# A change to a kernel

A Trainium2 kernel in Tile. Each change is traced through the code before it is run; then its result is given, and at the end why.

## The inputs

From the reference program:

~~~python
D_MODEL = 1024
BATCH = 1
SEQ = 1024
DEPTH = 1
GRID_W = 64
CTX_LEN = 256
D_MIX = D_MODEL
RET_DIM = 64
RET_WIDTH = D_MIX // 2
RET_HEADS = RET_WIDTH // RET_DIM
RWKV_DIM = 64
RWKV_WIDTH = D_MIX - RET_WIDTH
RWKV_HEADS = RWKV_WIDTH // RWKV_DIM
DECAY_LORA = 64
ICLR_LORA = 64
GATE_LORA = 128
CHUNK = 128
CONV_W = 3
N_EXPERTS = 16
EC_CAPACITY = 2
D_EXPERT = D_MODEL
ROPE_BASE = 10000.0
NORM_EPS = 1e-6
RWKV_GN_EPS = 64e-5
RET_COLS = 5 * RET_WIDTH
RWKV_SPLITS = (RWKV_WIDTH, RWKV_WIDTH, RWKV_WIDTH, DECAY_LORA, DECAY_LORA, ICLR_LORA, GATE_LORA, GATE_LORA)
RWKV_COLS = sum(RWKV_SPLITS)
D_IN = RET_COLS + RWKV_COLS
CHUNK_2 = 64
Q_BLOCK = 128
MAX_STREAM_OFFSET = 65536
LRU_WIDTH = D_MODEL
LRU_BLOCKS = 8
CONV_WIDTH = 4
LRU_C = 8.0
ATTN_HEADS = 8
ATTN_HEAD_DIM = D_MODEL // (2 * ATTN_HEADS)
ATTN_V_DIM = 2 * ATTN_HEAD_DIM
ATTN_QK_WIDTH = ATTN_HEADS * 2 * ATTN_HEAD_DIM
ATTN_WIDTH = ATTN_HEADS * ATTN_V_DIM
ROPE_THETA = 500000.0
MEM_TOKENS = 256
TOP_K = 2
def setup_inputs(seed=0):
    out = dict(first_inputs(seed))
    for name, value in second_inputs(seed + 1).items():
        if name != "x":
            out[name + "_2"] = value
    return out
def setup_inputs(seed=0):
    import zlib
    import numpy as np
    out = dict(_drawn_inputs(seed))
    spreads = {}
    factors = {'lru_ba_2': 24.692,
     'lru_bx_2': 8.0,
     'q_norm_2': 3.174,
     'k_norm_2': 3.111,
     'lambda_q1_2': 8.0,
     'lambda_k1_2': 8.0,
     'subln_2': 3.581,
     'norm_cx_2': 6.627,
     'norm_mem_2': 5.928,
     'cq_norm_2': 8.0,
     'ck_norm_2': 8.0,
     'b_group_2': 30.192,
     'b_router_2': 37.12,
     'lambda_q2_2': 8.0,
     'lambda_k2_2': 8.0,
     'norm_ffn_2': 8.0}
    for name, (base, spread) in spreads.items():
        noise = np.random.default_rng([zlib.crc32(name.encode()), seed]).standard_normal(out[name].shape)
        drawn = base * np.exp(spread * noise) if base else spread * noise
        out[name] = __import__('jax').numpy.asarray(drawn.astype(out[name].dtype))
    for name, factor in factors.items():
        out[name] = (out[name] * factor).astype(out[name].dtype)
    return out
~~~

## The kernel

This version passes the check below. Parts that the changes do not touch are left out, as marked.

~~~python
import math
from contextlib import ExitStack
import numpy as np
import concourse.bass as bass
import concourse.tile as tile
from concourse import mybir
from concourse._compat import with_exitstack
F32 = mybir.dt.float32
F32R = mybir.dt.float32r
BF16 = mybir.dt.bfloat16
I32 = mybir.dt.int32
U32 = mybir.dt.uint32
# ... lines 13 to 15 left out
PSUM = bass.MemoryType.PSUM
DRAM = bass.MemoryType.DRAM
P = 128
D = 1024
# ... lines 20 to 48 left out
class Weights:
    def __init__(self, E, pool, name, width, kper, raw_bufs, hl_bufs, raw_pool=None):
        self.E, self.pool, self.name = E, pool, name
# ... lines 52 to 55 left out
    def piece(self, src, ncols, k0, nk):
        E, nc = self.E, self.E.nc
# ... lines 58 to 60 left out
        raw = self.raw_pool.tile([P, w], F32, tag=f"{self.name}_raw", bufs=self.raw_bufs, name=f"{self.name}_raw{i}")
        hi = self.pool.tile([P, w], F32R, tag=f"{self.name}_hi", bufs=self.hl_bufs, name=f"{self.name}_hi{i}")
        lo = self.pool.tile([P, w], F32R, tag=f"{self.name}_lo", bufs=self.hl_bufs, name=f"{self.name}_lo{i}")
# ... lines 64 to 75 left out
    def full(self, src, ncols, nk=KD, kper=None):
        out = []
        kper = kper or self.kper
        for k0 in range(0, nk, kper):
            hi, lo = self.piece(src, ncols, k0, min(kper, nk - k0))
# ... lines 81 to 92 left out
    nc.gpsimd.tensor_tensor(r, t, E.mhalf.to_broadcast([P, n]), op=OP.pow)
    return r
def row_norm(E, pool, x, name, sq_bufs=None):
# ... lines 96 to 103 left out
    E.const = ctx.enter_context(tc.tile_pool(name="const", bufs=1))
    E.misc = ctx.enter_context(tc.tile_pool(name="misc", bufs=2))
    E.dram = ctx.enter_context(tc.tile_pool(name="dscratch", bufs=1, space=DRAM))
    E.ident = E.const.tile([P, P], F32, name="ident")
    nc.sync.dma_start(E.ident, consts["ident"])
    E.mhalf = E.const.tile([P, 1], F32, name="mhalf")
    nc.vector.memset(E.mhalf, -0.5)
    E.ones_row = E.const.tile([1, P], F32, name="ones_row")
    nc.vector.memset(E.ones_row, 1.0)
    E.ones_col = E.const.tile([P, 1], F32, name="ones_col")
    nc.vector.memset(E.ones_col, 1.0)
def phase_mod(E, A):
    nc, tc = E.nc, E.tc
    E.mod = E.const.tile([P, KD, 2], F32, name="modcols")
    E.s1 = E.const.tile([P, KD, 2], F32, name="s1")
    E.cs = E.const.tile([P, 2, KD], F32, name="cs")
    c2 = load_cols(E, "c2", [A.b_mod[0, 0:2 * D].rearrange("(r p) -> r p", p=P),
                             A.norm_gains[0, 0].rearrange("(r p) -> r p", p=P)])
    with tc.tile_pool(name="modp", bufs=1) as pool, tc.tile_pool(name="modps", bufs=1, space=PSUM) as pp:
# ... lines 123 to 139 left out
        tp = E.ps_small.tile([P, 512], F32, tag="sm", name="modtp")
# ... lines 141 to 149 left out
    E.bcd = E.dram.tile([4, D], F32, name="bcd")
# ... lines 151 to 182 left out
def phase_h(E, A):
    nc, tc = E.nc, E.tc
    E.hTh = E.hpool.tile([P, KD, TA], F32R, name="hTh")
    E.hTl = E.hpool.tile([P, KD, TA], F32R, name="hTl")
    with tc.tile_pool(name="php", bufs=3, side="right") as pool, tc.tile_pool(name="phps", bufs=3, space=PSUM, side="right") as pp:
        for g0, gn in ((0, 4), (4, 4), (8, 2)):
# ... lines 189 to 196 left out
            for k in range(KD):
                ps = pp.tile([P, 512], F32, tag="tp", name=f"htp{g0}_{k}")
# ... lines 199 to 208 left out
                hi, lo = (a[:, k, g0 * P:g0 * P + n] for a in (E.hTh, E.hTl))
# ... lines 210 to 214 left out
def phase_in(E, A):
# ... lines 216 to 230 left out
    E.FA = [[dt(f"FA{p}{d}", [P, NC, 2, C]) for d in range(2)] for p in range(NPAIR)]
    E.FB = [[dt(f"FB{p}{d}", [P, NC, 2, C]) for d in range(2)] for p in range(NPAIR)]
    E.VC = [dt(f"VC{p}", [TA, P]) for p in range(NPAIR)]
    E.BV = [dt(f"BV{p}", [P, T]) for p in range(NPAIR)]
    E.Ld = [dt(f"Ld{g}", [64, C, C]) for g in range(5)]
    E.SGd = [dt(f"SGd{d}", [P, T]) for d in range(2)]
    Ud = [dt(f"Ud{m}", [P, TA + 4]) for m in range(16)]
    E.RD = {n: dt(f"RD{n}", [TA if n in "kv" else T, 512]) for n in "qkvfb"}
    E.PT = E.rwk.tile([P, NPAIR, 2, NC], F32, name="PT")
    with ExitStack() as st:
        wp = st.enter_context(tc.tile_pool(name="inW", bufs=1))
        ep = st.enter_context(tc.tile_pool(name="inE", bufs=3))
        up = st.enter_context(tc.tile_pool(name="inU", bufs=1))
        tp = st.enter_context(tc.tile_pool(name="inT", bufs=1))
        rp = st.enter_context(tc.tile_pool(name="inR", bufs=1))
        pp = st.enter_context(tc.tile_pool(name="inP", bufs=4, space=PSUM))
# ... lines 247 to 318 left out
        def prep(p, bi):
# ... lines 320 to 324 left out
            tl = lambda tag, bufs=1: tp.tile([P, 512], F32, tag=tag, bufs=bufs, name=f"{tag}_{nm}")
# ... lines 326 to 430 left out
        def tri(g):
            B = 32
# ... lines 433 to 446 left out
            lo, hi = slice(0, B), slice(B, C)
# ... lines 448 to 521 left out
def phase_chain(E, A):
    nc, tc = E.nc, E.tc
    G = 4
    E.Yd = E.dram.tile([P, NPAIR, 2, 16, C], F32, name="Yd")
    with ExitStack() as st:
        ld = st.enter_context(tc.tile_pool(name="chL", bufs=2))
        wk = st.enter_context(tc.tile_pool(name="chW", bufs=2))
# ... lines 529 to 549 left out
        for p in range(NPAIR):
            S = wk.tile([P, 2, 2, C], F32, tag="ST", bufs=3, name=f"S0_{p}")
            nc.gpsimd.memset(S, 0.0)
            for g in range(5):
# ... lines 554 to 557 left out
                for d in range(2):
# ... lines 559 to 623 left out
                    r1, r2 = (0, 32) if d == 0 else (32, 0)
                    for c in range(G):
                        for h in range(2):
                            b = 64 * h
                            N = UT[:, c, h, 128 * h:128 * h + 64]
                            nc.tensor.matmul(px[b + r2:b + r2 + 32, c, 0:32], N[b + r1:b + r1 + 32, r2:r2 + 32],
                                             TD[b + r1:b + r1 + 32, c, r2:r2 + 32], start=True, stop=True)
                    X = wk.tile([P, G, 32], F32, tag="Xm", name=f"X_{nm}")
                    for h in range(2):
                        b = 64 * h + r2
                        nc.vector.tensor_copy(X[b:b + 32], px[b:b + 32, :, 0:32])
                    for c in range(G):
                        for h in range(2):
                            b = 64 * h
                            nc.tensor.matmul(px[b + r1:b + r1 + 32, c, 64:96], X[b + r2:b + r2 + 32, c, :],
                                             TD[b + r2:b + r2 + 32, c, r2:r2 + 32], start=True, stop=True)
                    for h in range(2):
                        b = 64 * h + r1
                        nc.vector.tensor_copy(TD[b:b + 32, :, r2:r2 + 32], px[b:b + 32, :, 64:96])
# ... lines 643 to 670 left out
                for i in range(G):
                    pc = ps_ch.tile([P, 2, 2, C], F32, tag="ch", name=f"pc{g}{p}{i}")
                    for d in range(2):
                        c = i if d == 0 else G - 1 - i
                        if not lat:
                            for h in range(2):
                                hs = slice(64 * h, 64 * h + 64)
                                nc.tensor.matmul(pc[hs, d, h, :], GQs[d][hs, c, hs], S[hs, d, h, :], start=True, stop=False)
# ... lines 679 to 682 left out
                        nc.tensor.matmul(pc[:, d].rearrange("p h v -> p (h v)"), GQs[d][:, c, :],
                                         S[:, d].rearrange("p h v -> p (h v)"), start=True, stop=False)
# ... lines 685 to 688 left out
                    S = wk.tile([P, 2, 2, C], F32, tag="ST", bufs=3, name=f"S{g}{p}{i}")
                    if lat:
                        for d, ci in ((0, cf + i), (1, cb + G - 1 - i)):
                            nc.vector.tensor_mul(S[:, d], pc[:, d], PT4[:, p, ci, d, :].unsqueeze(2).to_broadcast([P, 2, C]))
                    else:
                        nc.gpsimd.memset(S, 0.0)
                        for d, ci in ((0, cf + i), (1, cb + G - 1 - i)):
                            for h in range(2):
                                hs = slice(64 * h, 64 * h + 64)
                                nc.vector.tensor_scalar(S[hs, d, h], pc[hs, d, h], E.PT[hs, p, d, ci:ci + 1], None, op0=OP.mult)
# ... lines 699 to 709 left out
    tp = E.rst.enter_context(tc.tile_pool(name="reT", bufs=2, side="right"))
# ... lines 711 to 726 left out
def phase_retention(E, A, tabs, others):
    nc, tc = E.nc, E.tc
    E.LatD = E.dram.tile([T, 512], F32, name="LatD")
    kp, tp, pr_, rope, dmask, qdec, vdec, cdec, qTs, kvs = tabs
# ... lines 731 to 738 left out
    for hh in range(2):
        c0 = hh * 256
        cols = slice(c0, c0 + 256)
        kty = kp.tile([P, 8 * 8 * C], F32, tag="kty", name=f"kt{hh}")
        kt = kty[:, :10 * 4 * C].rearrange("p (t h d) -> p t h d", t=10, h=4)
        kT = kp.tile([P, 8, 2, P], F32, tag="kT", name=f"kT{hh}")
        vt = kp.tile([P, 10, 4, C], F32, tag="vt", name=f"vt{hh}")
        nc.gpsimd.dma_start(kt.rearrange("p t h d -> p t (h d)"), E.RD["k"][:, cols].rearrange("(t p) f -> p t f", p=P))
        nc.gpsimd.dma_start(vt.rearrange("p t h d -> p t (h d)"), E.RD["v"][:, cols].rearrange("(t p) f -> p t f", p=P))
        for t in range(0, 8, 2):
            do_rope(kt[:, t:t + 2], t, 2, f"k{hh}_{t}")
            pk = bank(f"kTp{hh}_{t}")
# ... lines 751 to 755 left out
        KV = kp.tile([P, 2, 10, 2, C], F32, tag="KV", name=f"KV{hh}")
        for t in (8, 0, 2, 4, 6):
            vfb = tp.tile([P, 2, 4, 2, C], F32, tag="vfb", bufs=1, name=f"vfb{hh}_{t}")
            for d in range(2):
                nc.gpsimd.tensor_mul(vfb[:, :, :, d, :], vt[:, t:t + 2],
                                     vdec[:, 4 * hh:4 * hh + 4, d].unsqueeze(1).unsqueeze(3).to_broadcast([P, 2, 4, C]))
            pk = bank(f"KVp{hh}_{t}")
# ... lines 763 to 769 left out
        for d, order in ((0, (8, 9, 0, 1, 2, 3, 4, 5, 6)), (1, (9, 8, 7, 6, 5, 4, 3, 2, 1))):
            for j in range(2):
                for t0, t1 in zip(order, order[1:]):
                    nc.vector.scalar_tensor_tensor(KV[:, j, t1, d, :], KV[:, j, t0, d, :],
                                                   cdec[:, 2 * hh + j:2 * hh + j + 1], KV[:, j, t1, d, :],
                                                   op0=OP.mult, op1=OP.add)
        yt = kp.tile([P, 8 * 8 * C], F32, tag="kty", name=f"Y{hh}")
        Y = yt.rearrange("p (t h d v) -> p t h d v", t=8, h=4, d=2)
        for t in range(8):
            q = tp.tile([P, 1, 4, C], F32, tag="q", name=f"q{hh}_{t}s")
            nc.gpsimd.dma_start(q.rearrange("p o h d -> p (o h d)"), E.RD["q"][t * P:(t + 1) * P, cols])
            do_rope(q, t, 1, f"q{hh}_{t}")
            pk = bank(f"qTp{hh}_{t}")
# ... lines 783 to 785 left out
            qd = tp.tile([P, 2, 2, P], F32, tag="qd", name=f"qd{hh}_{t}")
# ... lines 787 to 793 left out
            for d in range(2):
                nc.vector.tensor_mul(qd[:, d], pkv, qdec[:, 2 * hh:2 * hh + 2, d])
            psc = bank(f"rs{hh}_{t}")
# ... lines 797 to 800 left out
            pm = tp.tile([P, 2, 2, 2, P], F32, tag="pm", bufs=1, name=f"pm{hh}_{t}")
            for j in range(2):
                for h in range(2):
                    nc.vector.tensor_mul(pm[:, j, h], sv[:, j, h].unsqueeze(1).to_broadcast([P, 2, P]),
                                         dmask[:, 4 * hh + 2 * j + h])
            yb = bank(f"y_{hh}_{t}")
# ... lines 807 to 813 left out
            sq = tp.tile([P, 8, C], F32, tag="ysq", bufs=1, name=f"ysq{hh}_{t}")
            yv = Y[:, t].rearrange("p h d v -> p (h d) v")
            nc.scalar.activation(sq, yv, AF.Square)
            ss = tp.tile([P, 8], F32, tag="yss", name=f"yss{hh}_{t}")
            nc.vector.tensor_reduce(ss, sq, axis=AX.X, op=OP.add)
            r = rstd_col(E, tp, ss, 8, 1.0 / C, 1e-6, f"yr{hh}_{t}")
            nc.vector.tensor_mul(yv, yv, r.unsqueeze(2).to_broadcast([P, 8, C]))
            g = tp.tile([P, 2, 4, C], F32, tag="gs", name=f"gs{hh}_{t}")
# ... lines 822 to 828 left out
            if t % 2:
                others.pop(0)()
def phase_out(E, A):
    nc, tc = E.nc, E.tc
    with ExitStack() as st:
        pt = st.enter_context(tc.tile_pool(name="ouP", bufs=2, space=PSUM))
        cst = st.enter_context(tc.tile_pool(name="gnC", bufs=1, side="right"))
        tp = st.enter_context(tc.tile_pool(name="gnT", bufs=2, side="right"))
        pg = st.enter_context(tc.tile_pool(name="gnP", bufs=2, space=PSUM))
        lp = st.enter_context(tc.tile_pool(name="ouL", bufs=2, side="right"))
        wp = st.enter_context(tc.tile_pool(name="ouW", bufs=1))
        py = st.enter_context(tc.tile_pool(name="gnY", bufs=1, space=PSUM))
        to = st.enter_context(tc.tile_pool(name="ouT", bufs=2))
        po = st.enter_context(tc.tile_pool(name="ouO", bufs=2, space=PSUM))
        rp = st.enter_context(tc.tile_pool(name="ouG", bufs=1))
# ... lines 844 to 856 left out
        lps = pt.tile([P, 4, P], F32, tag="tr", name="lnps")
# ... lines 858 to 860 left out
        def gates(blk):
# ... lines 862 to 864 left out
            for i in range(2):
# ... lines 866 to 868 left out
                ps = pt.tile([P, 4, P], F32, tag="tr", name=f"ltp{t}")
# ... lines 870 to 924 left out
        for k in range(KD):
            raw = wp.tile([P, D], F32, tag="raw", bufs=3, name=f"woraw{k}")
            hi = wp.tile([P, D], F32R, name=f"wohi{k}")
            lo = wp.tile([P, D], F32R, name=f"wolo{k}")
            if k < 4:
                nc.sync.dma_start(raw, wo[k * P:(k + 1) * P])
            else:
                h, q = k % 2, (k - 4) // 2 * 2
                for a in range(2):
                    nc.sync.dma_start(raw[64 * a:64 * a + 64], rw[q + a, h])
            nc.scalar.copy(hi, raw)
            nc.gpsimd.tensor_sub(lo, raw, hi)
            wts.append((hi, lo))
        g1 = bc_row(E, rp, 0, "g1row")
        s2r = bc_row(E, rp, 1, "s2row")
        sh2 = bc_row(E, rp, 2, "sh2row")
        wr = rp.tile([P, KD, 16], F32, name="wrouter")
        nc.sync.dma_start(wr, A.w_router[0].rearrange("(k p) e -> p k e", p=P))
        lg = rp.tile([P, 8, 16], F32, name="routlg")
        lp32 = rp.tile([P, 8, 32], F32, name="routp")
        nc.vector.memset(lp32, 0.0)
        def route(t, h2):
            hT = to.tile([P, KD, P], F32, tag="hT", bufs=1, name=f"h2T{t}")
            for q in range(2):
                ps = pt.tile([P, 4, P], F32, tag="tr", name=f"h2p{t}{q}")
# ... lines 950 to 952 left out
            pl = pt.tile([P, 16], F32, tag="tr", name=f"rl{t}")
# ... lines 954 to 957 left out
        for blk in range(4):
            if blk < 3:
                lT.append(gates(blk + 1))
            lTh, lTl = lT[blk]
            for t in (2 * blk, 2 * blk + 1):
# ... lines 963 to 982 left out
                pend.append((t, h2))
                if t:
                    route(*pend.pop(0))
        route(*pend.pop(0))
# ... lines 987 to 998 left out
def phase_topk(E, tp, pp):
# ... lines 1000 to 1025 left out
    ps = pp.tile([P, 2, 16], F32, name="tkps")
# ... lines 1027 to 1030 left out
def transpose_split(E, pt, x, hi, lo, name, nk=KD):
    nc = E.nc
    for q in range(0, nk, 4):
        ps = pt.tile([P, 4, P], F32, tag="tr", name=f"{name}p{q}")
        for j in range(4):
            nc.tensor.transpose(ps[:, j], x[:, (q + j) * P:(q + j + 1) * P], E.ident)
        split_hl(E, ps, hi[:, q:q + 4], lo[:, q:q + 4])
def phase_moe1(E, A):
    nc, tc = E.nc, E.tc
    with ExitStack() as st:
        wp = st.enter_context(tc.tile_pool(name="m1W", bufs=1, side="right"))
        xp = st.enter_context(tc.tile_pool(name="m1X", bufs=2, side="right"))
        tp = st.enter_context(tc.tile_pool(name="m1T", bufs=2))
        pt = st.enter_context(tc.tile_pool(name="m1P", bufs=2, space=PSUM))
# ... lines 1045 to 1047 left out
        def piece(src):
            i = cnt[0]
            cnt[0] += 1
            raw = wp.tile([P, 2, D], F32, tag="raw", bufs=10, name=f"m1r{i}")
            hi = wp.tile([P, 2, D], F32R, tag="hi", bufs=3, name=f"m1h{i}")
            lo = wp.tile([P, 2, D], F32R, tag="lo", bufs=3, name=f"m1l{i}")
            nc.sync.dma_start(raw, src.rearrange("(k p) f -> p k f", p=P))
            nc.scalar.copy(hi, raw)
            (nc.gpsimd if i < 3 else nc.vector).tensor_sub(lo, raw, hi)
            return hi, lo
        def gather(e):
            xg = xp.tile([P, D], F32, tag="xg", bufs=3, name=f"xg{e}")
            nc.gpsimd.indirect_dma_start(out=xg, out_offset=None, in_=E.h2d,
                                         in_offset=bass.IndirectOffsetOnAxis(ap=E.idx[:, e:e + 1], axis=0))
            return xg
        def down(e, hT):
            ps = [pd.tile([P, 512], F32, tag=f"d{n}", name=f"dn{e}_{n}") for n in range(2)]
            for k2 in range(4):
                hi, lo = piece(A.w_down[0, e, k2 * 256:(k2 + 1) * 256])
                for j in range(2):
                    k = 2 * k2 + j
                    for n in range(2):
                        ns = slice(n * 512, (n + 1) * 512)
                        mm3(nc, ps[n], hT[0][:, k], hT[1][:, k], hi[:, j, ns], lo[:, j, ns], k == 0, k == KD - 1)
# ... lines 1072 to 1076 left out
        def xT(e, xg):
            hi = xp.tile([P, KD, P], F32R, tag="xh", name=f"xh{e}")
            lo = xp.tile([P, KD, P], F32R, tag="xl", name=f"xl{e}")
            transpose_split(E, pt, xg, hi, lo, f"xT{e}")
            return hi, lo
        pend = None
        xgs = [gather(0), gather(1)]
        cur = xT(0, xgs[0])
        for e in range(16):
            if e + 2 < 16:
                xgs.append(gather(e + 2))
# ... lines 1088 to 1097 left out
            hh = tp.tile([P, D], F32, tag="hh", name=f"hh{e}")
            for n in range(2):
                ns = slice(n * 512, (n + 1) * 512)
                nc.scalar.activation(hh[:, ns], ps[0][n], AF.Silu)
                nc.vector.tensor_mul(hh[:, ns], hh[:, ns], ps[1][n])
            if pend is not None:
                down(*pend)
            if e + 1 < 16:
                cur = xT(e + 1, xgs[e + 1])
            hi = tp.tile([P, KD, P], F32R, tag="hTh", name=f"hTh{e}")
            lo = tp.tile([P, KD, P], F32R, tag="hTl", name=f"hTl{e}")
            transpose_split(E, pt, hh, hi, lo, f"hT{e}")
            pend = (e, (hi, lo))
        down(*pend)
def phase_res2(E, A):
    nc, tc = E.nc, E.tc
    with ExitStack() as st:
        tp = st.enter_context(tc.tile_pool(name="r2T", bufs=3))
        cp = st.enter_context(tc.tile_pool(name="r2C", bufs=1))
        xp = st.enter_context(tc.tile_pool(name="r2X", bufs=3))
        pp = st.enter_context(tc.tile_pool(name="r2P", bufs=2, space=PSUM, side="right"))
# ... lines 1119 to 1136 left out
        for t in range(8):
            if t < 7:
                rows[t + 1] = residual(t + 1)
            xs.append(normed(t, rows.pop(t)))
            if t % 2:
                norm_T(E, tp, pp, xs[t - 1:], t - 1, E.hTh, E.hTl, E.c3[:, 0:8], f"r2_{t}", nc.gpsimd)
def norm_T(E, tp, pp, xs, t0, hTh, hTl, gcol, name, low=None):
    nc = E.nc
    n = len(xs) * P
    for k in range(KD):
        ps = pp.tile([P, 512], F32, tag="tp", name=f"{name}p{k}")
# ... lines 1148 to 1154 left out
        hi = hTh[:, k, t0 * P:t0 * P + n]
        nc.scalar.copy(hi, f[:, :n])
        (low or nc.vector).tensor_sub(hTl[:, k, t0 * P:t0 * P + n], f[:, :n], hi)
def col_proj(E, pp, wts, hTh, hTl, t0, n, name, nk=KD, tag="proj"):
    ps = pp.tile([P, 512], F32, tag=tag, name=name)
    for k in range(nk):
        mm3(E.nc, ps[:, :n], wts[k][0], wts[k][1], hTh[:, k, t0:t0 + n], hTl[:, k, t0:t0 + n], k == 0, k == nk - 1)
# ... lines 1162 to 1181 left out
    E.cl = pool.tile([P, 8], F32, name="cl")
    E.ncl = pool.tile([P, 8], F32, name="ncl")
    nc.vector.tensor_scalar(E.cl, acc, -8.0, None, op0=OP.mult)
    nc.vector.tensor_scalar(E.ncl, acc, 8.0, None, op0=OP.mult)
def phase_lru(E, A):
# ... lines 1187 to 1189 left out
    with ExitStack() as st:
        wp = st.enter_context(tc.tile_pool(name="luW", bufs=1, side="right"))
        gp = st.enter_context(tc.tile_pool(name="luG", bufs=1))
        s2 = ExitStack()
        tp = s2.enter_context(tc.tile_pool(name="luT", bufs=1, side="right"))
        pp = st.enter_context(tc.tile_pool(name="luP", bufs=4, space=PSUM))
        pq = st.enter_context(tc.tile_pool(name="luQ", bufs=2, space=PSUM))
        W = Weights(E, wp, "luW", P, 8, 2, 2)
# ... lines 1198 to 1203 left out
        for m in range(KD):
# ... lines 1205 to 1208 left out
            for h in range(2):
                ps = col_proj(E, pp, wts, E.hTh, E.hTl, h * 512, 512, f"lup{m}{h}")
# ... lines 1211 to 1235 left out
            for h in range(2):
                hs = slice(h * 512, (h + 1) * 512)
                ps = col_proj(E, pp, wts, E.hTh, E.hTl, h * 512, 512, f"lgp{m}{h}")
# ... lines 1239 to 1243 left out
        tp = st.enter_context(tc.tile_pool(name="luS", bufs=1, side="right"))
        for m in range(KD):
            wts = W.full(w_in[:, 5 * D + m * P:5 * D + (m + 1) * P], P)
            s = tp.tile([P, T], F32, tag="s", bufs=2, name=f"sg{m}")
            for h in range(2):
                ps = col_proj(E, pp, wts, E.hTh, E.hTl, h * 512, 512, f"sgp{m}{h}")
                nc.scalar.activation(s[:, h * 512:(h + 1) * 512], ps, AF.Sigmoid)
            wts = W.full(A.w_lru_o_2[0, :, m * P:(m + 1) * P], P)
            for h in range(2):
                hs = slice(h * 512, (h + 1) * 512)
                ps = col_proj(E, pp, wts, gh, gl, h * 512, 512, f"ylp{m}{h}")
                nc.vector.tensor_mul(s[:, hs], s[:, hs], ps)
            nc.gpsimd.dma_start(E.mixd[m * P:(m + 1) * P], s)
def rope_setup(E, A):
    nc, tc = E.nc, E.tc
    E.ct = E.const.tile([P, 8, 8], F32, name="ropec")
    E.st = E.const.tile([P, 8, 8], F32, name="ropes")
    with tc.tile_pool(name="rs", bufs=1) as tp:
# ... lines 1262 to 1270 left out
        M = 12582912.0
# ... lines 1272 to 1287 left out
def phase_attn(E, A):
    nc, tc = E.nc, E.tc
    w_in = A.w_in_2[0]
    with ExitStack() as st:
        tp = st.enter_context(tc.tile_pool(name="atT", bufs=2))
        vp = st.enter_context(tc.tile_pool(name="atV", bufs=2))
        wp = st.enter_context(tc.tile_pool(name="atW", bufs=1))
        kp = st.enter_context(tc.tile_pool(name="atK", bufs=2))
        cp = st.enter_context(tc.tile_pool(name="atC", bufs=1))
        pp = st.enter_context(tc.tile_pool(name="atP", bufs=2, space=PSUM, side="right"))
        pt = st.enter_context(tc.tile_pool(name="atR", bufs=2, space=PSUM))
        pa = st.enter_context(tc.tile_pool(name="atS", bufs=4, space=PSUM))
        W = Weights(E, wp, "atW", 256, 2, 2, 6)
        LO, HI = slice(0, 64), slice(64, 128)
        def qk_unit(wts, u, dst, nm):
            qh, ql, ks = dst
            ps = pp.tile([P, 512], F32, tag="pj", name=f"ap{nm}")
# ... lines 1305 to 1327 left out
            def finish():
                pr = pt.tile([P, 4, P], F32, tag="tr", name=f"atr{nm}")
# ... lines 1330 to 1342 left out
        def v_unit(wts, u, v, nm):
            ps = pp.tile([P, 512], F32, tag="pj", name=f"ap{nm}")
# ... lines 1345 to 1369 left out
        def gate_units():
            hold = {}
            def unit(m, h):
                if h == 0:
                    hold[m] = W.full(w_in[:, 6 * D + m * P:6 * D + (m + 1) * P], P)
                ps = col_proj(E, pp, hold[m], E.hTh, E.hTl, h * 512, 512, f"gap{m}{h}", tag="pj")
# ... lines 1376 to 1380 left out
        def run(unit):
            f = unit()
            while pend:
                pend.pop(0)()
            if f is not None:
                pend.append(f)
        def flush():
            while pend:
                pend.pop(0)()
        state = {}
        def scores(hp, j, b):
# ... lines 1392 to 1397 left out
            nk = (b + 1) * P
            pr = tp.tile([P, 2, T], F32, tag="prob", name=f"pr{nm}")
            half = nk if nk <= 512 else 512 if nk >= 768 else nk - 256
            qs = slice(b * P, (b + 1) * P)
            for i, (n0, n1) in enumerate([(0, nk)] if nk == half else [(0, half), (half, nk)]):
# ... lines 1403 to 1408 left out
                for m in range(2):
                    if n1 == nk:
# ... lines 1411 to 1414 left out
        def weights(hp, j, b, pr):
            s = state[2 * hp + j, "st"][:, b]
            nk = (b + 1) * P
            if nk > 512:
                nc.vector.tensor_tensor(s[:, 0:2], s[:, 0:2], s[:, 4:6], op=OP.min)
            for m in range(2):
                nc.scalar.activation(pr[:, m, :nk], pr[:, m, :nk], AF.Exp, scale=-1.0, bias=s[:, m:m + 1],
# ... lines 1422 to 1424 left out
            nc.vector.scalar_tensor_tensor(pr[:, 0, :nk], pr[:, 1, :nk], s[:, 5:6], pr[:, 0, :nk], op0=OP.mult, op1=OP.add)
        def turned(hp, j, b, pr):
            nm = f"{2 * hp + j}_{b}"
            wT = tp.tile([P, 8, P], F32, tag="wT", name=f"wT{nm}")
            for k0 in range(0, b + 1, 4):
                k1 = min(b + 1, k0 + 4)
                px = pt.tile([P, 4, P], F32, tag="tr", name=f"pwT{nm}{k0}")
# ... lines 1432 to 1435 left out
        def back(hp, j, b, wT):
# ... lines 1437 to 1442 left out
            o = pt.tile([P, 4, P], F32, tag="tr", name=f"po{nm}")
# ... lines 1444 to 1448 left out
        def head_end(h):
# ... lines 1450 to 1455 left out
            def finish():
                oT = tp.tile([P, 8, P], F32, tag="wT", name=f"oT{h}")
                for q in range(2):
                    px = pt.tile([P, 4, P], F32, tag="tr", name=f"poT{h}{q}")
# ... lines 1460 to 1480 left out
        for i, (a, s) in enumerate(((A.q_norm_2, 0.125), (A.k_norm_2, 1.0))):
# ... lines 1482 to 1484 left out
            for j, (cs, lo) in enumerate(((E.ct, 0), (E.st, 8), (E.ct, 8), (E.st, 0))):
                for m in range(2):
                    nc.vector.scalar_tensor_tensor(tab[:, j, :, 2 * i + m], cs, s,
                                                   gt[:, i, lo:lo + 8].unsqueeze(1).to_broadcast([P, 8, 8]),
# ... lines 1489 to 1492 left out
        pg = pt.tile([P, 4, P], F32, tag="tr", name="gainps")
# ... lines 1494 to 1504 left out
        for n, (hp, j, b) in enumerate(steps):
# ... lines 1506 to 1530 left out
            if ends and b == 1:
                ends.pop(0)()
            if b == 7:
                ends.append(head_end(2 * hp + j))
        for f in last + ends:
            f()
def phase_mix2(E, A):
# ... lines 1538 to 1543 left out
    with ExitStack() as st:
        pp = st.enter_context(tc.tile_pool(name="mxP", bufs=3, space=PSUM))
        with ExitStack() as s2:
            op = s2.enter_context(tc.tile_pool(name="mxO", bufs=1, side="right"))
            otp = s2.enter_context(tc.tile_pool(name="mxI", bufs=3, side="right"))
            wp = s2.enter_context(tc.tile_pool(name="mxW", bufs=1, side="right"))
            tp = s2.enter_context(tc.tile_pool(name="mxT", bufs=2, side="right"))
            W = Weights(E, wp, "mxW", P, 8, 2, 2)
# ... lines 1552 to 1559 left out
            for m in range(KD):
# ... lines 1561 to 1567 left out
                for h in range(2):
                    hs = slice(h * 512, (h + 1) * 512)
                    ps = col_proj(E, pp, wts, oh, ol, h * 512, 512, f"yap{m}{h}")
# ... lines 1571 to 1573 left out
        wp = E.h3s.enter_context(tc.tile_pool(name="mwW", bufs=1, side="right"))
        E.crC = E.h3s.enter_context(tc.tile_pool(name="crC", bufs=1))
        qp = E.h3s.enter_context(tc.tile_pool(name="crQ", bufs=2))
        tp = st.enter_context(tc.tile_pool(name="mwT", bufs=2, side="right"))
        xp = st.enter_context(tc.tile_pool(name="mxX", bufs=1, side="right"))
        pt = st.enter_context(tc.tile_pool(name="mwP", bufs=2, space=PSUM))
        E.W3 = W = Weights(E, wp, "mwW", 512, 2, 2, 8, rawp)
        xs = [None] * 8
        E.hTh, E.hTl = mh, ml
        turn = lambda a, b: norm_T(E, tp, pt, xs[a:b], a, mh, ml, E.c3[:, 72:80], f"cx{a}")
# ... lines 1584 to 1595 left out
        E.cross_q = project, pj
        wout = [W.full(A.w_out_2[0, :, n * 512:(n + 1) * 512], 512) for n in range(2)]
        for n in range(2):
# ... lines 1599 to 1601 left out
            for t in range(8):
# ... lines 1603 to 1606 left out
                ps = pp.tile([P, 512], F32, tag="proj", name=f"wo2{n}{t}")
# ... lines 1608 to 1617 left out
        E.qs = {0: project(0), 1: project(1)}
# ... lines 1619 to 1629 left out
def phase_mem(E, A):
    nc, tc = E.nc, E.tc
    with ExitStack() as st:
        tp = st.enter_context(tc.tile_pool(name="meT", bufs=1))
        wp = st.enter_context(tc.tile_pool(name="meW", bufs=1))
        pp = st.enter_context(tc.tile_pool(name="meP", bufs=3, space=PSUM))
# ... lines 1636 to 1639 left out
        for t in range(2):
# ... lines 1641 to 1649 left out
            xs.append(x)
        for k in range(KD):
            ps = pp.tile([P, 512], F32, tag="tp", name=f"memT{k}")
# ... lines 1653 to 1656 left out
        for n in range(2):
            w = wp.tile([P, KD, 512], F32, tag="w", bufs=2, name=f"mew{n}")
# ... lines 1659 to 1661 left out
            for t in range(2):
                ps = pp.tile([P, 512], F32, tag="tp", name=f"mkv{n}{t}")
# ... lines 1664 to 1670 left out
                keys.append(kn)
        for t, kn in enumerate(keys):
# ... lines 1673 to 1681 left out
            pr = pp.tile([P, 512], F32, tag="tp", name=f"mkT{t}")
# ... lines 1683 to 1685 left out
def phase_cross(E, A):
    nc, tc = E.nc, E.tc
    with ExitStack() as st:
        cp = E.crC
        tp = st.enter_context(tc.tile_pool(name="crT", bufs=2))
        pt = st.enter_context(tc.tile_pool(name="crR", bufs=2, space=PSUM))
        ps_ = st.enter_context(tc.tile_pool(name="crS", bufs=3, space=PSUM))
        pl_ = st.enter_context(tc.tile_pool(name="crL", bufs=1, space=PSUM))
        project, pp = E.cross_q
        E.r2 = Route2(E, E.r2p, pl_)
# ... lines 1696 to 1705 left out
        def scores(t, q):
            pr = pt.tile([P, 4, P], F32, tag="tr", name=f"cqT{t}")
# ... lines 1708 to 1712 left out
            for g in range(2):
# ... lines 1714 to 1724 left out
                ws.append(p_)
            return ws
        def values(t, ws):
            pT = tp.tile([P, 4, 2, P], F32, tag="pT", bufs=1, name=f"cpT{t}")
            for g in range(2):
                pr = pt.tile([P, 4, P], F32, tag="tr", name=f"cpTp{t}{g}")
# ... lines 1731 to 1742 left out
        def output(t, oh, ol):
            x = tp.tile([P, D], F32, tag="x", bufs=2, name=f"x4_{t}")
            nc.sync.dma_start(x, E.x3d[sl(t)])
            for n in range(2):
                ns = slice(n * 512, (n + 1) * 512)
                ps = pp.tile([P, 512], F32, tag="pj", name=f"co{t}{n}")
# ... lines 1749 to 1756 left out
        def route(t, x):
            hT = tp.tile([P, KD, P], F32, tag="hT", bufs=1, name=f"h3T{t}")
            for q in range(2):
                pr = pt.tile([P, 4, P], F32, tag="tr", name=f"h3p{t}{q}")
# ... lines 1761 to 1768 left out
            stages.append(E.r2.logits(t, lg))
# ... lines 1770 to 1774 left out
        for t in range(11):
            if 0 < t < 7:
                qs[t + 1] = project(t + 1)
            if 0 < t < 9:
                os_[t - 1] = values(t - 1, ws.pop(t - 1))
            advance()
            if t < 8:
                ws[t] = scores(t, qs.pop(t))
            advance()
            if 1 < t < 10:
                xs[t - 2] = output(t - 2, *os_.pop(t - 2))
            advance()
            if t > 2:
                route(t - 3, xs.pop(t - 3))
        while stages:
            advance()
        E.r2.first()
NE2 = 32
NXB = 15
class Route2:
    def __init__(self, E, tp, pp):
        nc = E.nc
        t_ = lambda shape, n, dt=F32: tp.tile(shape, dt, name=n)
        self.E, self.tp, self.pp = E, tp, pp
        self.iota = t_([P, P], "iota")
        nc.gpsimd.dma_start(self.iota, E.consts["iota"])
        self.tok = t_([P, 9], "tokid")
        nc.gpsimd.dma_start(self.tok, E.consts["tokid"])
        self.tri, self.ones = t_([P, P], "tri", BF16), t_([P, P], "ones", BF16)
        nc.gpsimd.dma_start(self.tri, E.consts["tri"])
        nc.gpsimd.memset(self.ones, 1.0)
        self.eid, self.pj, self.wgt = t_([P, 8, 2], "eid"), t_([P, 8, 2], "pj"), t_([P, 8, 2], "wgt")
        self.cm = t_([P, 9, 32], "cm", BF16)
        nc.gpsimd.memset(self.cm[:, 0], 0.0)
        self.slot, self.swt = t_([P, 32], "slots"), t_([P, 32], "slotw")
        nc.gpsimd.memset(self.slot, -1.0)
        nc.gpsimd.memset(self.swt, 0.0)
        self.g8 = t_([P, 8], "g8")
        nc.gpsimd.memset(self.g8, -3.0e38)
    def logits(self, t, lg):
        E, nc = self.E, self.E.nc
        t_ = lambda shape, n, dt=F32: self.tp.tile(shape, dt, tag="rt" + n, name=f"rt{n}{t}")
        nc.vector.tensor_copy(self.g8[:, 0:4], lg[:, 0:4])
        v, i = t_([P, 8], "v"), t_([P, 8], "i", U32)
        nc.vector.max(v, self.g8)
        nc.vector.max_index(i, v, self.g8)
        gi = t_([P, 1], "gi")
        nc.vector.tensor_copy(gi, i[:, 0:1])
        oh, em, el, ev = t_([P, 4], "oh"), t_([P, 4, 8], "em"), t_([P, 8], "el"), t_([P, 8], "ev")
# ... lines 1824 to 1827 left out
        k = t_([P, 8], "k", U32)
# ... lines 1829 to 1832 left out
        O, M = t_([P, 2, 32], "O"), t_([P, 32], "M", BF16)
        nc.vector.tensor_tensor(O, self.iota[:, 0:32].unsqueeze(1).to_broadcast([P, 2, 32]),
                                eid.unsqueeze(2).to_broadcast([P, 2, 32]), op=OP.is_equal)
        nc.vector.tensor_add(M, O[:, 0], O[:, 1])
        yield
        pos = self.pp.tile([P, 32], F32, tag="lg", name=f"pos{t}")
# ... lines 1839 to 1842 left out
        op = t_([P, 2, 32], "op")
        nc.vector.tensor_mul(op, O, pos.unsqueeze(1).to_broadcast([P, 2, 32]))
        nc.vector.tensor_reduce(pj, op, axis=AX.X, op=OP.add)
        S, R = t_([P, 2, P], "S"), t_([P, 2, 2, 32], "R")
        nc.vector.tensor_tensor(S, self.iota.unsqueeze(1).to_broadcast([P, 2, P]), pj.unsqueeze(2).to_broadcast([P, 2, P]),
                                op=OP.is_equal)
        nc.vector.tensor_scalar(R[:, 0], O, self.tok[:, t:t + 1], None, op0=OP.mult)
        nc.vector.tensor_add(self.cm[:, t + 1], self.cm[:, t], M)
        ge, gs, e1, sm = t_([P, 4], "ge"), t_([P, 1], "gs"), t_([P, 1], "e1"), t_([P, 1], "sm")
        nc.vector.tensor_scalar(ge, lg[:, 0:4], v[:, 0:1], None, op0=OP.subtract)
        nc.scalar.activation(ge, ge, AF.Exp, accum_out=gs)
        nc.vector.tensor_sub(e1, ev[:, 1:2], ev[:, 0:1])
        nc.scalar.activation(e1, e1, AF.Exp)
        nc.vector.scalar_tensor_tensor(sm, e1, 1.0, gs, op0=OP.add, op1=OP.mult)
        w = self.wgt[:, t]
        nc.vector.reciprocal(w[:, 0:1], sm)
        nc.vector.tensor_mul(w[:, 1:2], w[:, 0:1], e1)
        yield
        ps = self.pp.tile([P, 2, 32], F32, tag="lg", name=f"slot{t}")
        for c, acc in enumerate((self.slot, self.swt)):
            if c:
                nc.vector.tensor_mul(R[:, 1], O, w.unsqueeze(2).to_broadcast([P, 2, 32]))
            for j in range(2):
                nc.tensor.matmul(ps[:, c], S[:, j], R[:, c, j], start=(j == 0), stop=(j == 1))
            nc.vector.tensor_add(acc, acc, ps[:, c])
    def tables(self, slot, swt, n, dst):
        E, nc = self.E, self.E.nc
        gid, did, wt = dst
        nc.vector.tensor_scalar(gid, slot, 0.0, None, op0=OP.max)
        nc.vector.tensor_copy(wt, swt)
        un = self.tp.tile([P, 32], F32, tag="rtun", name=f"rtun{n}")[:, 0:n]
        nc.vector.tensor_scalar(un, slot, -0.5, self.tok[:, 8:9], op0=OP.is_lt, op1=OP.mult)
        nc.vector.scalar_tensor_tensor(did, slot, 0.0, un, op0=OP.max, op1=OP.add)
# ... lines 1876 to 1882 stand in the diff
        cnt = pp.tile([P, 32], F32, tag="tr", name="cnt")
# ... lines 1884 to 1890 stand in the diff
        xb, ob = t_([P, 32], "xb"), t_([P, 32], "ob")
        nc.vector.memset(ob, 1.0)
# ... lines 1893 to 1899 stand in the diff
        nc.vector.tensor_scalar(E.xe, xf, float(NE2 - 1), None, op0=OP.min)
        eid, pj = (a.rearrange("p t j -> p (t j)") for a in (self.eid, self.pj))
        k, kc, row = t_([P, 16], "kblk"), t_([P, 16, 7], "kcmp"), t_([P, 16], "krow")
        nc.vector.tensor_tensor(kc, pj.unsqueeze(2).to_broadcast([P, 16, 7]), th.unsqueeze(1).to_broadcast([P, 16, 7]),
# ... lines 1904 to 1910 stand in the diff
        blk = t_([P, 16], "kb")
# ... lines 1912 to 1918 stand in the diff
                             self.tok[:, 0:8].unsqueeze(2).unsqueeze(3).to_broadcast([P, 8, 2, NXB]))
# ... lines 1920 to 1926 stand in the diff
                nc.tensor.matmul(ps.rearrange("p a b -> p (a b)"), S[:, i - i0], R[:, i].rearrange("p a b -> p (a b)"),
                                 start=(i == 0), stop=(i == 15))
        slot = t_([P, NXB], "kslot")
        nc.vector.tensor_scalar(slot, ps[:, 0], -1.0, None, op0=OP.add)
        self.tables(slot, ps[:, 1], NXB, (E.gid2, E.did2, E.swt2))
def phase_moe2(E, A):
    nc, tc = E.nc, E.tc
    with ExitStack() as st:
        rp = st.enter_context(tc.tile_pool(name="m2R", bufs=1))
        tp = st.enter_context(tc.tile_pool(name="m2T", bufs=2, side="right"))
        wp = st.enter_context(tc.tile_pool(name="m2W", bufs=1, side="right"))
        fp = st.enter_context(tc.tile_pool(name="m2F", bufs=1, side="right"))
        pt = st.enter_context(tc.tile_pool(name="m2P", bufs=2, space=PSUM))
        pg = st.enter_context(tc.tile_pool(name="m2G", bufs=2, space=PSUM))
        pd = st.enter_context(tc.tile_pool(name="m2D", bufs=1, space=PSUM))
        cnt = [0]
# ... lines 1943 to 1949 stand in the diff
            nc.scalar.copy(hi, raw)
# ... lines 1951 to 1963 stand in the diff
            ps = [pg.tile([P, 512], F32, tag=f"g{n}", name=f"m2g{nm}_{n}") for n in range(2)]
            for k2 in range(4):
                wh, wl = piece(wgu(k2))
                for j in range(2):
                    k = 2 * k2 + j
                    for n in range(2):
                        ns = slice(n * 512, (n + 1) * 512)
# ... lines 1971 to 1977 stand in the diff
        def down(wd, h, col, wcol, nm):
            ps = [pd.tile([P, 512], F32, tag=f"d{n}", name=f"m2d{nm}_{n}") for n in range(2)]
            for k2 in range(2):
                wh, wl = piece(wd(k2))
                for j in range(2):
                    k = 2 * k2 + j
# ... lines 1984 to 2011 stand in the diff
        down(WD(last), turn(h, 4, f"h{last}"), E.did[:, last:NE2], E.swt[:, last:NE2], last)
        _, (nx,) = nc.values_load_multi_w_load_instructions(E.nx[0:1, 0:1], min_val=0, max_val=NXB)
        with tc.If(nx > 0):
            with tc.For_i(0, nx, 1) as i:
                e = nc.sync.value_load(E.xe[0:1, bass.ds(i, 1)], min_val=0, max_val=NE2 - 1)
                col = tp.tile([P, 2], I32, tag="xcol", name="xcol")
                wcol = tp.tile([P, 1], F32, tag="xwt", name="xwt")
                nc.vector.tensor_copy(col[:, 0:1], E.gid2[:, bass.ds(i, 1)])
                nc.vector.tensor_copy(col[:, 1:2], E.did2[:, bass.ds(i, 1)])
                nc.vector.tensor_copy(wcol, E.swt2[:, bass.ds(i, 1)])
                xg = gather(col[:, 0:1], "x")
                wg = lambda k2: A.w_gate_up_2[0, bass.ds(e, 1), k2 * 256:(k2 + 1) * 256].rearrange("o k f -> (o k) f")
                wd = lambda k2: A.w_down_2[0, bass.ds(e, 1), k2 * 256:(k2 + 1) * 256].rearrange("o k f -> (o k) f")
                h = gate_up(wg, turn(xg, KD, "xx"), "x")
                down(wd, turn(h, 4, "hx"), col[:, 1:2], wcol, "x")
        for i, q in enumerate((nc.sync, nc.scalar)):
            q.dma_start(E.out[i * 512:(i + 1) * 512], E.x4d[i * 512:(i + 1) * 512])
def alloc2(E):
    dt = lambda n, s, d=F32: E.dram.tile(s, d, name=n)
    for n in ("x2d", "mixd", "sgad", "otd", "x3d", "h3d"):
        setattr(E, n, dt(n, [D, D]))
    E.x4d = dt("x4d", [T + P, D])
def setup2(E, A, tk):
    nc, tc = E.nc, E.tc
    rows = lambda a: a.rearrange("(r p) -> r p", p=P)
    with tc.tile_pool(name="pssm2", bufs=1, space=PSUM) as E.ps_small:
        E.c3 = load_cols(E, "c3", [rows(A.norm_mix_2[0]), A.conv_w_2[0].rearrange("j (r p) -> (j r) p", p=P)] +
                         [rows(a[0]) for a in (A.conv_b_2, A.lru_ba_2, A.lru_bx_2, A.lru_lambda_2, A.norm_cx_2, A.norm_mem_2)])
    E.mkT = E.const.tile([P, 4, TC], F32, name="mkT")
    E.mv = E.const.tile([P, 2, 512], F32, name="mv")
# ... lines 2042 to 2044 left out
def block2(E, A):
# ... lines 2046 to 2048 left out
        E.hTh = hp.tile([P, KD, T], F32R, name="hT2h")
        E.hTl = hp.tile([P, KD, T], F32R, name="hT2l")
# ... lines 2051 to 2053 left out
    for x, n in (("", NE2), ("2", NXB)):
        setattr(E, "gid" + x, ct("gid" + x, [P, n], I32))
        setattr(E, "did" + x, ct("did" + x, [P, n], I32))
        setattr(E, "swt" + x, ct("swt" + x, [P, n]))
    E.nx = ct("nx", [1, 1], I32)
    E.xe = ct("xe", [1, NXB], I32)
# ... lines 2060 to 2067 left out
    E.x1d, E.h2d, E.accd = dt("x1d"), dt("h2d"), dt("accd")
    E.Td = [E.dram.tile([64, C, C], F32, name=f"Td{g}") for g in range(5)]
    E.gv = E.const.tile([P, 16], F32, name="gv")
    E.idx = E.const.tile([P, 16], I32, name="idx")
# ... lines 2072 to 2082 left out
    E.const = ctx.enter_context(tc.tile_pool(name="const2", bufs=1))
    with tc.tile_pool(name="ap", bufs=1) as ap_:
        E.affT = ap_.tile([64, T // 2], F32, name="affT")
# ... lines 2086 to 2092 left out
    E = Env()
    E.tc, E.nc, E.ctx, E.consts = tc, tc.nc, ctx, consts
    setup(E, consts)
    alloc2(E)
    E.out = out
    first(E, A)
    block2(E, A)
def shape_constants():
# ... lines 2101 to 2118 left out
    R=np.stack([np.concatenate([cs,cs],1),np.concatenate([-sn,sn],1)],1)
    c['rope']=np.ascontiguousarray(R.reshape(8,128,2,64).transpose(1,0,2,3))
# ... lines 2121 to 2146 left out
def kernel(**inputs):
# ... lines 2148 to 2156 left out
    for name in _INS:
        setattr(A, name, dram(f"in_{name}_dram", inputs[name]))
# ... lines 2159 to 2164 left out
~~~

## The check

Each version is built for the chip and then run in the instruction-level simulator with its race detector on. The run must end, and the outputs must be finite and agree with the reference within bounds. A version can fail by a data race, a semaphore race, a deadlock, NaN or inf, wrong values, a read of memory that it has not written, or a refusal by the build. The simulator fills memory that was never written with NaN and refuses most reads of bytes that still belong to an earlier tile. Tile gives a tile its slot at its first write; tiles of one tag take their slots in the order in which the code first writes them, while other ready work may be reordered; a deadlock over slots is found when the kernel is built.

## Change 1, to the kernel above

~~~diff
--- before.py
+++ after.py
@@ -1876,7 +1876,7 @@
     def first(self):
         E = self.E
         self.tables(self.slot, self.swt, NE2, (E.gid, E.did, E.swt))
-    def further(self, tp, pp):
+    def further(self, tp, bp, pp):
         E, nc = self.E, self.E.nc
         t_ = lambda shape, n, dt=F32: tp.tile(shape, dt, name=n)
         iota = self.iota
@@ -1884,7 +1884,12 @@
         nc.tensor.matmul(cnt, self.ones, self.cm[:, 8], start=True, stop=True)
         th = t_([P, 7], "th")
         nc.vector.tensor_scalar(th, iota[:, 1:8], float(P), None, op0=OP.mult)
-        nb, nbc = t_([P, 32], "nb"), t_([P, 32, 7], "nbc")
+        big = bp.tile([P, D], F32, tag="y", bufs=1, name="further")
+        R = big[:, 0:32 * NXB].rearrange("p (i c n) -> p i c n", i=16, c=2)
+        eq = big[:, 32 * NXB:48 * NXB].rearrange("p (i n) -> p i n", i=16)
+        nbc = big[:, 48 * NXB:48 * NXB + 224].rearrange("p (e n) -> p e n", e=32)
+        wide = lambda n: bp.tile([P, 512], F32, tag="hh", bufs=1, name=n)
+        nb = t_([P, 32], "nb")
         nc.vector.tensor_tensor(nbc, cnt.unsqueeze(2).to_broadcast([P, 32, 7]), th.unsqueeze(1).to_broadcast([P, 32, 7]),
                                 op=OP.is_gt)
         nc.vector.tensor_reduce(nb, nbc, axis=AX.X, op=OP.add)
@@ -1893,7 +1898,7 @@
         nc.vector.tensor_tensor_scan(xb, ob, nb, 0.0, op0=OP.mult, op1=OP.add)
         nc.vector.tensor_sub(ob, xb, nb)
         nc.vector.tensor_copy(E.nx, xb[0:1, 31:32])
-        xe, xf = t_([1, NXB, 32], "xe"), t_([1, NXB], "xf")
+        xe, xf = wide("xe")[0:1, 0:NXB * 32].rearrange("p (n e) -> p n e", n=NXB), t_([1, NXB], "xf")
         nc.vector.tensor_tensor(xe, xb[0:1].unsqueeze(1).to_broadcast([1, NXB, 32]),
                                 iota[0:1, 0:NXB].unsqueeze(2).to_broadcast([1, NXB, 32]), op=OP.is_le)
         nc.vector.tensor_reduce(xf, xe, axis=AX.X, op=OP.add)
@@ -1904,7 +1909,7 @@
                                 op=OP.is_ge)
         nc.vector.tensor_reduce(k, kc, axis=AX.X, op=OP.add)
         nc.vector.scalar_tensor_tensor(row, k, -float(P), pj, op0=OP.mult, op1=OP.add)
-        O = t_([P, 16, 32], "kone")
+        O = wide("kone").rearrange("p (i e) -> p i e", i=16)
         nc.vector.tensor_tensor(O, iota[:, 0:32].unsqueeze(1).to_broadcast([P, 16, 32]),
                                 eid.unsqueeze(2).to_broadcast([P, 16, 32]), op=OP.is_equal)
         nc.vector.tensor_mul(O, O, ob.unsqueeze(1).to_broadcast([P, 16, 32]))
@@ -1912,7 +1917,6 @@
         nc.vector.tensor_reduce(blk, O, axis=AX.X, op=OP.add)
         nc.vector.tensor_add(blk, blk, k)
         nc.vector.tensor_mul(blk, blk, kc[:, :, 0])
-        eq, R = t_([P, 16, NXB], "keq"), t_([P, 16, 2, NXB], "kR")
         nc.vector.tensor_tensor(eq, iota[:, 1:NXB + 1].unsqueeze(1).to_broadcast([P, 16, NXB]),
                                 blk.unsqueeze(2).to_broadcast([P, 16, NXB]), op=OP.is_equal)
         nc.vector.tensor_mul(R[:, :, 0].rearrange("p (t j) n -> p t j n", j=2), eq.rearrange("p (t j) n -> p t j n", j=2),
@@ -1920,7 +1924,7 @@
         nc.vector.tensor_mul(R[:, :, 1], eq, self.wgt.rearrange("p t j -> p (t j)").unsqueeze(2).to_broadcast([P, 16, NXB]))
         ps = pp.tile([P, 2, NXB], F32, tag="tr", name="xslots")
         for i0 in range(0, 16, 4):
-            S = tp.tile([P, 4, P], F32, tag="kS", name=f"kS{i0}")
+            S = wide(f"kS{i0}").rearrange("p (i r) -> p i r", i=4)
             nc.vector.tensor_tensor(S, iota.unsqueeze(1).to_broadcast([P, 4, P]),
                                     row[:, i0:i0 + 4].unsqueeze(2).to_broadcast([P, 4, P]), op=OP.is_equal)
             for i in range(i0, i0 + 4):
@@ -1943,7 +1947,7 @@
         def piece(src):
             i = cnt[0]
             cnt[0] += 1
-            raw = (rp if i % 10 < 8 else wp).tile([P, 2, D], F32, tag="raw", bufs=8 if i % 10 < 8 else 2, name=f"m2r{i}")
+            raw = (rp if i % 13 < 9 else wp).tile([P, 2, D], F32, tag="raw", bufs=9 if i % 13 < 9 else 4, name=f"m2r{i}")
             hi = wp.tile([P, 2, D], F32R, tag="hi", bufs=3, name=f"m2h{i}")
             lo = wp.tile([P, 2, D], F32R, tag="lo", bufs=3, name=f"m2l{i}")
             nc.sync.dma_start(raw, src.rearrange("(k p) f -> p k f", p=P))
@@ -1951,13 +1955,13 @@
             (nc.gpsimd if i < 3 else nc.vector).tensor_sub(lo, raw, hi)
             return hi, lo
         def gather(col, nm):
-            xg = tp.tile([P, D], F32, tag="xg", bufs=3, name=f"m2x{nm}")
+            xg = tp.tile([P, D], F32, tag="xg", name=f"m2x{nm}")
             nc.gpsimd.indirect_dma_start(out=xg, out_offset=None, in_=E.h3d,
                                          in_offset=bass.IndirectOffsetOnAxis(ap=col, axis=0))
             return xg
         def turn(x, nk, nm):
-            hi = tp.tile([P, nk, P], F32R, tag=f"th{nk}", name=f"m2th{nm}")
-            lo = tp.tile([P, nk, P], F32R, tag=f"tl{nk}", name=f"m2tl{nm}")
+            hi = tp.tile([P, nk, P], F32R, tag=f"th{nk}", bufs=nk // 4, name=f"m2th{nm}")
+            lo = tp.tile([P, nk, P], F32R, tag=f"tl{nk}", bufs=nk // 4, name=f"m2tl{nm}")
             transpose_split(E, pt, x, hi, lo, f"m2T{nm}", nk)
             return hi, lo
         def gate_up(wgu, x, nm, between=()):
@@ -1971,7 +1975,7 @@
                         mm3(nc, ps[n], x[0][:, k], x[1][:, k], wh[:, j, ns], wl[:, j, ns], k == 0, k == KD - 1)
                 if k2 < len(between):
                     between[k2]()
-            h = tp.tile([P, 512], F32, tag="hh", name=f"m2h_{nm}")
+            h = tp.tile([P, 512], F32, tag="hh", bufs=1, name=f"m2h_{nm}")
             nc.scalar.activation(h, ps[0], AF.Silu)
             nc.vector.tensor_mul(h, h, ps[1])
             return h
@@ -1984,28 +1988,29 @@
                     for n in range(2):
                         ns = slice(n * 512, (n + 1) * 512)
                         mm3(nc, ps[n], h[0][:, k], h[1][:, k], wh[:, j, ns], wl[:, j, ns], k == 0, k == 3)
-            y = tp.tile([P, D], F32, tag="y", name=f"m2y{nm}")
+            y = tp.tile([P, D], F32, tag="y", bufs=1, name=f"m2y{nm}")
             for n in range(2):
                 nc.scalar.activation(y[:, n * 512:(n + 1) * 512], ps[n], AF.Copy, scale=wcol)
             nc.gpsimd.indirect_dma_start(out=E.x4d, out_offset=bass.IndirectOffsetOnAxis(ap=col, axis=0),
                                          in_=y, in_offset=None, compute_op=OP.add)
         WG = lambda e: (lambda k2: A.w_gate_up_2[0, e, k2 * 256:(k2 + 1) * 256])
         WD = lambda e: (lambda k2: A.w_down_2[0, e, k2 * 256:(k2 + 1) * 256])
-        xgs = [gather(E.gid[:, e:e + 1], e) for e in range(3)]
+        xgs = [gather(E.gid[:, e:e + 1], e) for e in range(2)]
         xT, hT = {0: turn(xgs[0], KD, "x0")}, {}
         h = None
         for e in range(NE2):
-            if e + 3 < NE2:
-                xgs.append(gather(E.gid[:, e + 3:e + 4], e + 3))
+            if e + 2 < NE2:
+                xgs.append(gather(E.gid[:, e + 2:e + 3], e + 2))
             def hidden():
                 if h is not None:
                     hT[e - 1] = turn(h, 4, f"h{e - 1}")
             def inputs():
                 if e + 1 < NE2:
                     xT[e + 1] = turn(xgs[e + 1], KD, f"x{e + 1}")
-            h = gate_up(WG(e), xT.pop(e), e, (hidden, inputs))
-            if e == 3:
-                E.r2.further(fp, pt)
+            def further():
+                if e == 3:
+                    E.r2.further(fp, tp, pt)
+            h = gate_up(WG(e), xT.pop(e), e, (hidden, inputs, further))
             if e:
                 down(WD(e - 1), hT.pop(e - 1), E.did[:, e - 1:e], E.swt[:, e - 1:e], e - 1)
         last = NE2 - 1
~~~

### Trace

1. The diff, hunk by hunk.
- `further(self, tp, bp, pp)`: takes an extra pool.
- `big`: a [P, 1024] F32 tile on tag "y". `R`, `eq` and `nbc` become column views of it. `wide` makes [P, 512] tiles on tag "hh"; `nb` stays in `tp`.
- `xe`, `O` and `S`: now `wide` tiles. The old `eq, R` line is removed.
- `piece`: raw slots go from 8 + 2 (period 10) to 9 + 4 (period 13).
- `gather`: tag "xg" goes from 3 slots to the pool's 2.
- `turn`: `bufs=nk // 4`, so 2 for nk = 8 and 1 for nk = 4.
- `h` on "hh" and `y` on "y": 1 slot each.
- Main loop: prefetch distance 3 becomes 2. `further` moves from after `gate_up` to the third `between` slot, with pools `fp, tp, pt`.

2. Do the views of `big` stay inside it and apart?
- `R` is columns 0:480; 16·2·15 = 480.
- `eq` is 480:720; 16·15 = 240.
- `nbc` is 720:944; 32·7 = 224.
- The end, 944, is below 1024 and the three are disjoint.
- The matmul operand `R[:, i].rearrange("p a b -> p (a b)")` has steps 15 and 1 over 2×15, so it flattens to 30 contiguous columns.
- Columns 944:1024 are never written and no view reads them.
- `R[:, :, 0]` and `R[:, :, 1]` are both written before the matmuls, so every column of `R` has a writer.

3. Do the `wide` views fit? `xe` takes `[0:1, 0:480]` as 15×32, `kone` is 16·32 = 512, and `kS` is 4·128 = 512. All are F32 in SBUF on VectorE or as a matmul operand, the same engines and dtypes as before. `xe`'s inputs and output all start at partition 0, so the VectorE two-quadrant hazard does not arise. Closed.

4. Lifetimes on tag "hh" with one slot. First writes in code order around e = 3: m2h_2 (end of `gate_up(2)`), xe, kone, kS0, kS4, kS8, kS12, m2h_3. Is m2h_2 read after xe takes the slot? Its reader is `hidden`, `hT[e - 1] = turn(h, 4, ...)`, run at k2 = 0 of `gate_up(3)`; `further` runs at k2 = 2. So its last read is traced before xe's first write.
- xe is last read by `tensor_reduce(xf, xe...)`, before kone.
- kone is last read by `tensor_reduce(blk, O...)`, before kS0.
- Each kS is read by its four matmuls before the next kS is made.
- m2h_3 is written after the k2 = 3 matmuls, later than kS12's readers.

No tile needs a successor in its own slot before its release.

5. Tag "y" with one slot: m2y0, m2y1, `big`, m2y2. m2y1 comes from `down(1)` after `gate_up(2)`; its scatter precedes `big`. `big` first receives `nbc`, and its last reader is the i = 15 matmul, inside `gate_up(3)`. m2y2 is written by `down(2)` after `gate_up(3)` returns. The new waits therefore run backwards in code order only.

6. Does `further` in the middle of `gate_up(3)` form a cycle through PE and VectorE? The `ps` accumulators g0/g1 are open with k2 = 0..2 done. The xslots matmuls need kS from VectorE, which needs `self` state, `cnt` and the "hh" slot. None of these needs the k2 = 3 piece, `m2h_3`, or a later lo. Conversely the k2 = 3 `tensor_sub(lo, raw, hi)` needs a lo slot freed by matmuls on an earlier piece, none of which needs anything later. The graph is acyclic.

7. Open accumulation in PSUM. Per the Trainium skill's PSUM page, a first matmul clears written-bits over its own 2 KiB bank only. `cnt` and `xslots` live in `pt` (tag "tr"), while g0/g1 live in `pg`; two live tiles never share a bank. In "tr" (2 slots) the `inputs` transposes at k2 = 1 are copied out first; `cnt`, then `xslots`, take turns, and `self.tables` reads xslots before `hidden` of e = 4 asks for a bank. The open groups are undisturbed.

8. "xg" with two slots. Before the loop come gather 0 and 1, then `turn(xgs[0])`.
- e = 0: gather 2 takes xg0's slot, already turned; `inputs` turns xg1.
- e = 1: gather 3 takes xg1's slot.
- e = 15: gather 17 takes xg15's slot, turned at e = 14.
- e = 29: gather 31 is the last; e = 30 turns `xgs[31]`, and e = 31 skips `inputs`.

List length stays at e + 3 while e + 2 < 32, so index e + 1 always exists.

9. th4/tl4 with one slot. hT[e−1] is written in `hidden` of e and read by `down(e−1)` after `gate_up(e)`. hT[e−2] was read by `down(e−2)` at the end of trip e−1, ahead of it. At the tail `turn(h, 4, "h31")` follows `down(30)`. In the dynamic loop each "hx" tile is turned, used by `down`, then done. th8 keeps two: xT[e] in use, xT[e+1] filling, as the code needs.

10. `between` now has three entries; `if k2 < len(between)` calls them at k2 = 0, 1, 2. `further` closes over e and is called within the same trip. It writes `E.nx`, `E.xe` and the gid2/did2/swt2 tables at e = 3, long before `values_load` and the loop. `self.cm` and `self.slot` were finished in the cross phase.

11. Raw rotation. Pieces in the static part are 32·6 = 192. i = 0..8 use rp's nine slots, 9..12 wp's four, 13 returns to rp. In the dynamic body i = 192..197: 192 % 13 = 10, so three go to wp and then 195 % 13 = 0, so three go to rp. Each is consumed by its scalar copy and sub. No slot is held.

12. Space, per partition. Added: three more raw tiles, 3·8192 = 24576. Released:
- xg 4096, y 4096, hh 2048, th4 + tl4 4096: 14336.
- From `fp`: nbc 896, xe 1920, kone 2048, keq 960, kR 1920, kS 2048: 9792.

That is 24128 in all, so net growth is 448 bytes. The printed pools of the phase come to rp 72, wp 80 and tp about 34 KiB, plus about 1 KiB in `fp`: close to 187 of about 208 KiB. The constants include mkT and mv at 4 KiB each; other resident pools lie in omitted lines, so the total cannot be formed. Nothing printed shows an overflow.

13. Weighing. The riskiest new access is `big` and the `wide` tiles borrowing single "y" and "hh" slots mid-`gate_up`; `hidden` at k2 = 0 and `down(1)` before trip 3 close it, since the previous owners' last reads come earlier in code. The remaining doubt is the 448 bytes against an unprinted slack. The forecast is a pass, with a refusal for space as the main alternative.

Verdict before the run: it passes the check (chance of passing: 83 in 100).

### Result

The version passed the check.

## Why change 1 passed

A near version deadlocked:

~~~text
DeadlockException: Deadlock detected!
Tile m2x7_33100 (needed by I-33103, InstDMACopy from kernel.py::1959) is waiting for a slot of tag 'xg' of pool 'm2T' (bufs=2); all of that tag's slots are held by m2x5_32733, m2x6_32950.
Tile m2y2_32944 (needed by I-32945, InstActivation from kernel.py::1993) is waiting for a slot of tag 'y' of pool 'm2T' (bufs=1); all of that tag's slots are held by further_32843.
Tile xe_32853 (needed by I-32855, InstTensorTensor from kernel.py::1902) is waiting for a slot of tag 'hh' of pool 'm2T' (bufs=1); all of that tag's slots are held by m2h_3_32836.
[cut]
~~~

From that version to this one:

~~~diff
--- before.py
+++ after.py
@@ -2008,7 +2008,8 @@
                 if e + 1 < NE2:
                     xT[e + 1] = turn(xgs[e + 1], KD, f"x{e + 1}")
-            h = gate_up(WG(e), xT.pop(e), e, (hidden, inputs))
-            if e == 3:
-                E.r2.further(fp, tp, pt)
+            def further():
+                if e == 3:
+                    E.r2.further(fp, tp, pt)
+            h = gate_up(WG(e), xT.pop(e), e, (hidden, inputs, further))
             if e:
                 down(WD(e - 1), hT.pop(e - 1), E.did[:, e - 1:e], E.swt[:, e - 1:e], e - 1)
~~~

The likeliest break is the single "hh" slot. `wide` puts xe, kone and the kS tiles into the same slot that carries `h` from one `gate_up` to the next `hidden`. The deciding rule comes from the check's description and the message: tiles of one tag take slots in code order, and a tile waits while all of that tag's slots are held; for the single "hh" slot here, that is until the holder's last reader has run.

The line that keeps it right is `(hidden, inputs, further)`. `hidden` at k2 = 0 reads m2h_2, so the slot is free when `further` runs at k2 = 2. m2h_3 is written only after k2 = 3, behind kS12.

The near version called `E.r2.further(fp, tp, pt)` after `gate_up` had returned. m2h_3 then stood before xe, and its reader is `hidden` of trip 4, traced after `further`. The message shows this: xe waits for "hh", held by m2h_3.

The ring is likely closed by tag "tr". The transposes of m2h_3 take their "tr" tiles after xslots, and xslots' matmuls need a kS that queues behind xe. The printed message is cut before any "tr" line.

m2y2 waiting on `further` follows, since `big` is held until those matmuls have read `R`. The xg wait comes further downstream.

On a chip. No chip run of this version is shown, and a pass in the simulator leaves that open.

The trace in hindsight. The forecast was right. Step 4 decided it: it listed the "hh" order as m2h_2, xe, kone, the four kS, m2h_3 and placed `hidden` before `further`, the very order the near version lacked. Steps 5 and 6 closed the "y" slot and the engine cycle in the same way.

The recount gives 944 columns of `big`, 192 static pieces with 192 % 13 = 10, and 24576 bytes added against 24128 released, net 448.

Step 12 left the space total open because other resident pools are in omitted lines; the build accepted it, which settles that doubt.

To carry over. When scratch tiles are moved onto a single-slot tag that also carries a value between loop trips, check that the carried tile's last reader is traced before the first scratch write, and that the next carried tile is first written after the last scratch tile.
